# A change to a kernel

A Trainium2 kernel in Tile. Each change is traced through the code before it is run; then its result is given, and at the end why.

## The inputs

From the reference program:

~~~python
D_MODEL = 1024
BATCH = 1
SEQ = 512
DEPTH = 1
D_MIX = D_MODEL
SSM_WIDTH = D_MIX // 4
POOL_WIDTH = D_MIX // 4
ATT_WIDTH = D_MIX // 2
N_PROJ = SSM_WIDTH + POOL_WIDTH + 3 * ATT_WIDTH
SSM_GROUP = 16
SSM_GROUPS = SSM_WIDTH // SSM_GROUP
SSM_STATE = 64
SSM_DT_MIN = 1e-3
SSM_DT_MAX = 1e-1
POOL_WINDOWS = (2, 4, 8, 16)
POOL_GROUP = POOL_WIDTH // len(POOL_WINDOWS)
ATT_HEAD_DIM = 64
ATT_HEADS = ATT_WIDTH // ATT_HEAD_DIM
MOBA_BLOCK = 256
MOBA_TOPK = 3
MOBA_Q_CHUNK = 32
REL_BUCKETS = 32
REL_MAX_DIST = 128
MOE_GROUPS = 4
MOE_EXPERTS_PER_GROUP = 4
MOE_EXPERTS = MOE_GROUPS * MOE_EXPERTS_PER_GROUP
MOE_TOPK = 2
D_EXPERT = D_MODEL // 4
RMS_EPS = 1e-6
NEG_INF = -1e30
kernel_name = 'hybrid_s5_pool_moba_hmoe'
~~~

The reference program's inputs, by name, type and shape:

~~~text
x: float32 [1, 512, 1024]
rel_bias: float32 [32, 8]
norm1_g: float32 [1, 1024]
w_in: float32 [1, 1024, 2048]
ssm_a_re: float32 [1, 16, 64]
ssm_a_im: float32 [1, 16, 64]
ssm_log_dt: float32 [1, 16]
ssm_b_re: float32 [1, 16, 64, 16]
ssm_b_im: float32 [1, 16, 64, 16]
ssm_c_re: float32 [1, 16, 16, 64]
ssm_c_im: float32 [1, 16, 16, 64]
ssm_d: float32 [1, 256]
ssm_glu_w: float32 [1, 256, 256]
ssm_glu_b: float32 [1, 256]
pool_w: float32 [1, 4, 64, 64]
pool_b: float32 [1, 256]
pool_scale: float32 [1, 256]
w_out: float32 [1, 1024, 1024]
norm2_g: float32 [1, 1024]
moe_group_w: float32 [1, 1024, 4]
moe_group_b: float32 [1, 4]
moe_router_w: float32 [1, 4, 1024, 4]
moe_router_b: float32 [1, 4, 4]
moe_w_gate: float32 [1, 16, 1024, 256]
moe_w_up: float32 [1, 16, 1024, 256]
moe_w_down: float32 [1, 16, 256, 1024]
final_norm_g: float32 [1024]
~~~

## The kernel

This version passes the check below. Parts that the changes do not touch are left out, as marked.

~~~python
import math
from contextlib import ExitStack
import numpy as np
import concourse.bass as bass
import concourse.tile as tile
from concourse import bass_utils, mybir
F16 = mybir.dt.float16
F32 = mybir.dt.float32
I32 = mybir.dt.int32
U32 = mybir.dt.uint32
AF = mybir.ActivationFunctionType
ALU = mybir.AluOpType
AX = mybir.AxisListType
PSUM = bass.MemoryType.PSUM
DRAM = bass.MemoryType.DRAM
P = 128
D = 1024
S = 512
KD = D // P
NT = S // P
NPROJ = 2048
G = 16
GH = 8
NS = 64
H = 16
T = 8
NCH = S // T
HD = 64
NPAIR = 4
NB = 32
TW = 576
VW = TW + HD - 1
NE = 16
FE = 256
NEG = -1e30
EPS = 1e-6
SA = 16.0
SW = 256.0
ISC = 1.0 / (SA * SW)
PI = math.pi
CAPACITY = 96
STG = 5
LOW = -3.0e38
SP_COLS = 3 * GH + 4 * GH * H
C_ID = 0
C_TRI = P
C_IOTA = 2 * P
C_EBASE = C_IOTA + 4
C_EYE = C_EBASE + NE
C_W16 = C_EYE + H
C_WIN = C_W16 + NE
C_RC = C_WIN + 2
C_SPARE = C_RC + 32
C_TOK = C_SPARE + 2 * NT
C_ELIM = C_TOK + NT
C_COL = C_ELIM + NE
C_W = C_COL + P
LOG = None
OPT = dict(xg1=0, wr=6, dpc=0, fly=3, back=1, mtp=1, gu6=("xT",1), nxt=3, p15=("scatd",3), inflight=9, dpta=0.4, dpy=0, rawx=4, hold=(9,0,0), holdx=2, ux=0, load="b", rs=False, v0rank=2, v0pool=None, mr=0)
def _free(ap):
    n = 1
    for s in ap.shape[1:]:
        n *= s
    return n
def _bytes(ap):
    n = mybir.dt.size(ap.dtype)
    for s in ap.shape:
        n *= s
    return n
class _Engine:
    def __init__(self, flow, name, real, cost):
        self._flow, self._name, self._real, self._cost = flow, name, real, cost
    def __getattr__(self, op):
        f = getattr(self._real, op)
        def issue(*args, **kw):
            r = f(*args, **kw)
            out = kw["out"] if "out" in kw else args[0]
            self._flow.charge(self._name, op, *self._cost(op, out, args, kw))
            if LOG is not None:
                LOG.append((r.ins.name, self._name, op, self._flow.t))
            return r
        return issue
class Flow:
    GAP = 0.1
# ... lines 85 to 89 left out
        self.live = []
# ... lines 91 to 100 left out
        self.sp = _Engine(self, "sp", nc.sync, self._sp)
    @staticmethod
    def _pe(op, out, args, kw):
        n = _free(out)
        wide = mybir.dt.size(args[1].dtype) == 4
        if op == "transpose":
            t = n * (2 if wide else 1) / 2400
        else:
            t = max(n * 4, 480) / 2400 if wide else max(n, 60) / 2400
            if out.shape[0] <= 64:
                t *= 0.55
        return t + 0.003, None
    @staticmethod
    def _dve(op, out, args, kw):
        src = [x for x in list(args[1:]) + list(kw.values()) if hasattr(x, "shape")]
        n = max([_free(out)] + [_free(x) for x in src])
        ps = any(x.space == PSUM for x in [out] + src)
        fast = op in ("tensor_copy", "tensor_scalar") and not ps
        if op == "memset":
            return n / 1900 + 0.01, None
        if op == "reciprocal":
            n *= 6.1
        return (n * (0.5 if fast else 1.0) + (120 if ps else 65)) / 960, None
    def _act(self, op, out, args, kw):
        if op == "dma_start":
            return 0.06, _bytes(out) / 360e3
        t = (_free(args[1]) + 112) / 1200 + (0.09 if "bias" in kw or "accum_out" in kw else 0)
        f = args[2] if len(args) > 2 else None
        if f not in (None, AF.Copy, AF.Square) and f != self.table:
            self.table = f
            t += 1.28
        return t, None
    @staticmethod
    def _pool(op, out, args, kw):
        n = _free(out)
        if op == "indirect_dma_start":
            return 1.05, _bytes(kw["in_"]) / 360e3
        if op == "dma_start":
            return 1.0, _bytes(out) / 360e3
        if op == "tensor_tensor":
            return 0.1 + n * 0.0024, None
        if op == "memset":
            return 0.05 + n / 950, None
        return 0.1 + n * 0.0036, None
    @staticmethod
    def _sp(op, out, args, kw):
        return 0.06, _bytes(out) / 360e3
    def charge(self, eng, op, busy, dma):
        if eng != self.cur:
            self.t += self.GAP if self.cur == "pe" else 0.0
            self.cur = eng
        s = max(self.t, self.free.get(eng, 0.0))
        self.free[eng] = s + busy
        self.t = s + busy + (0.0 if eng == "pe" else self.GAP)
        if dma is not None:
            q = max(self.t + 1.2, self.free.get("dma", 0.0))
            self.free["dma"] = q + dma
            self.done = max(self.done, q + dma + 1.0)
    def sig(self, *names):
        self.sigs += [(n, False) for n in names]
    def sig_dma(self, *names):
        self.sigs += [(n, True) for n in names]
    def give(self, *toks):
        self.gives += [(k, False) for k in toks]
    def give_dma(self, *toks):
        self.gives += [(k, True) for k in toks]
    def tokens(self, name, n):
        self.tok.setdefault(name, []).extend([self.t] * n)
    def spawn(self, rank, gen):
        self.live.append([rank, gen, self.t, None])
    def _head(self, s):
        try:
            h = next(s[1])
        except StopIteration:
            return False
        s[3] = h if isinstance(h, tuple) else (h,)
        return True
# ... lines 178 to 234 left out
def hybrid_trunk_kernel(tc, a, out, cap=CAPACITY, dbg=None):
    nc = tc.nc
    ES = ExitStack
    CAP = cap
    NSLOT = NE * CAP
    NXT = OPT["nxt"]
    fl = Flow(nc)
    v, act, pe, pool, sp = fl.v, fl.act, fl.pe, fl.pool, fl.sp
    M = {}
    def dump(name, ap):
        if dbg is not None and name in dbg:
            nc.gpsimd.dma_start(dbg[name], ap)
# ... lines 247 to 249 left out
    dram = top.enter_context(tc.tile_pool(name="dram", bufs=1, space=DRAM))
    def pool_of(es, name, bufs=1, side="left"):
        return es.enter_context(tc.tile_pool(name=name, bufs=bufs, side=side, reuse_waits="tile"))
    x_scr = dram.tile([NSLOT + 2 * S, 2 * D], F16, name="x_scr")
    m_scr = dram.tile([NSLOT + 2 * S, 2], F32, name="m_scr")
    acc_scr = dram.tile([S + P, D], F32, name="acc_scr")
    kp_scr = dram.tile([H, G, 15 * H], F32, name="kp_scr")
    cov_scr = dram.tile([P, NE, NT], F32, name="cov_scr")
    t_scr = dram.tile([8, HD * (VW + 1)], F32, name="t_scr")
    phE, phP, phR, phQ, phA, phX = (ES() for _ in range(6))
    cst = pool_of(top, "cst")
    stage = pool_of(top, "stage", STG)
    bk = pool_of(phX, "bk")
    prep = pool_of(phP, "prep")
    GU = (("s0a", "s0b"), ("p4", "p5"), ("p0", "p1"), ("p8", "p9"), ("p10", "p11"), ("p2", "p7"), ("g6a", "g6b"))
    DN = ("s0d", "p6", "p12", "p13", "p3", "p14", "p15")
    def page(tag, shape, dt, name):
        src = M["s0"] if tag[0] == "s" else M["late"] if tag[0] == "g" else bk
        return src.tile(shape, dt, tag=tag, name=name)
    cpk = cst.tile([P, C_W], F32, name="cpk")
    ident = cpk[:, C_ID:C_ID + P]
    nhalf = cst.tile([P, 1], F32, name="nhalf")
    v.memset(nhalf, -0.5)
    hpi = cst.tile([P, 1], F32, name="hpi")
    v.memset(hpi, PI / 2)
    small = cst.tile([P, 6], F32, name="small")
    slot_i = cst.tile([P, NT, 2], I32, name="slot_i")
    cov = cst.tile([P, NE, NT], F32, name="cov")
    ss2 = cst.tile([P, NT, 2], F32, name="ss2")
    hot = cst.tile([P, NT, 2, NE], F16, name="hot")
    base16 = cst.tile([1, NE], F16, name="base16")
    tri16 = cst.tile([P, P], F16, name="tri16")
    one16 = cst.tile([P, P], F16, name="one16")
    zero = cst.tile([P, 512], F16, name="zero")
    cnt = cst.tile([P, 1], F32, name="cnt")
    flag = cst.tile([1, 1], I32, name="flag")
    psA = phA.enter_context(tc.tile_pool(name="psA", bufs=1, space=PSUM))
    BANKS = {"mm": 3, "at": 2, "tr": 2, "po": 1}
    for k_, n_ in BANKS.items():
        fl.tokens(k_, n_)
    def bank(tag, name):
        return psA.tile([P, 512], F32, tag=tag, name=name, bufs=BANKS[tag])
    gp_ = pool_of(phQ, "gp_", 1, "right")
    rw = gp_.tile([P, KD, 20], F32, name="rw")
    rbias = gp_.tile([P, 20], F32, name="rbias")
    pw_sb = gp_.tile([P, 2, P], F32, name="pw_sb")
    ap_ = pool_of(phE, "ap_", 1, "right")
    tb = ap_.tile([P, NPAIR, TW], F32, name="tb")
# ... lines 298 to 307 left out
    xs4 = cst.tile([P, 512], F32, name="xs4")
    xts = cst.tile([P, NXT, 2 * KD, CAP], F16, name="xts")
    PASSES = ((0, 0), (1, 0), (0, 1))
    def split(hi, lo, src, scale):
        act.activation(hi, src, AF.Copy, scale=scale)
        v.scalar_tensor_tensor(lo, src, scale, hi, ALU.mult, ALU.subtract)
    def split_steps(hi, lo, src, scale, on_pool, end):
        if on_pool:
            act.activation(src, src, AF.Copy, scale=scale)
            act.activation(hi, src, AF.Copy)
            yield "pool"
            pool.tensor_tensor(lo, src, hi, ALU.subtract)
        else:
            act.activation(hi, src, AF.Copy, scale=scale)
            yield "dve"
            v.scalar_tensor_tensor(lo, src, scale, hi, ALU.mult, ALU.subtract)
        end()
    def less_busy(margin):
        return fl.free.get("dve", 0.0) > max(fl.t, fl.free.get("pool", 0.0)) + margin
    g1 = gp_.tile([P, D], F32, tag="g", name="g1")
    spar = prep.tile([P, SP_COLS], F32, name="spar")
    sd = prep.tile([32, GH], F32, name="sd")
# ... lines 330 to 360 left out
    def stage_load(key, srcs, shape):
        st = stage.tile([P, 1024], F32, tag="stg", name="st_" + "_".join(str(k) for k in key))
        stv = st.rearrange("p (a b) -> p a b", a=shape[0])
        if len(srcs) == 1:
            sp.dma_start(stv, srcs[0])
        else:
            for i, p_ in enumerate(srcs):
                sp.dma_start(stv[:, i, :], p_)
        staged[key] = stv
        fl.sig_dma(key)
    UNITS = ("v0", "u", "q0", "k0", "p", "q1", "k1", "v1")
    COL0 = {"u": 0, "p": 256, "q0": 512, "q1": 768, "k0": 1024, "k1": 1280, "v0": 1536, "v1": 1792}
    def s_unit_loads():
        for i, u in enumerate(UNITS):
            src = a["w_in"][:, COL0[u]:COL0[u] + 256].rearrange("(k p) n -> p k n", p=P)
            for j in range(2):
                yield "sp", ((("xl", 1) if OPT["load"] in ("base", "c") else ("wl",0) if OPT["load"]=="a" and j and 0 else "wgo"),) if i == 0 else (("start", UNITS[i - 2]),) if i > 1 else (("xl", OPT["ux"]),), ("stg",)
                stage_load(("ld", u, j), [src[:, 4 * j:4 * j + 4, :]], [4, 256])
                if i == 0:
                    fl.sig(("wl", j))
    def staged_split(rank, key, hi, lo, on_pool, left, *sigs):
        def end():
            fl.give("stg")
            left[0] -= 1
            if not left[0]:
                fl.sig(*sigs)
        fl.spawn(rank, split_steps(hi, lo, staged.pop(key), SW, on_pool, end))
    def s_unit_splits():
        for i, u in enumerate(UNITS):
            left = [2]
            for j in range(2):
                yield "act", (("ld", u, j),) + (("rs",) if OPT["rs"] or i else ()), ("win",) if j == 0 else ()
                if j == 0:
                    wt[u] = page(f"p{12 + i % 2}", [P, 2, KD, 256], F16, "w_" + u)
                w = wt[u][:, :, 4 * j:4 * j + 4, :]
                staged_split(OPT["v0rank"] if i == 0 else 2, ("ld", u, j), w[:, 0], w[:, 1], less_busy(1.0) if i or OPT["v0pool"] is None else OPT["v0pool"], left, ("w", u))
    def s_norm1(t):
        yield "act", (("x", t), "g1") + (("cpk",) if OPT["load"] == "base" else ())
        junk = xs4.bitcast(F16)
        ss, ms, rs = (prep.tile([P, 1], F32, name=f"{n}{t}") for n in ("ss", "ms", "rs"))
# ... lines 401 to 416 left out
    def s_norm1_out(t, q, pt):
        yield "act"
        pv = pt.rearrange("p (i n) -> p i n", i=4)
        split(hT[0][:, q * 4:q * 4 + 4, t * P:(t + 1) * P],
              hT[1][:, q * 4:q * 4 + 4, t * P:(t + 1) * P], pv, SA)
        fl.give("tr")
        fl.sig(("hT", t, q))
    HT = tuple(("hT", t, q) for t in range(NT) for q in range(2))
    are, aim, ldt = (spar[:, i * GH:(i + 1) * GH] for i in range(3))
# ... lines 426 to 429 left out
    def sm():
        n_small[0] += 1
        return prep.tile([P, GH], F32, tag=f"sm{n_small[0]}", name=f"sm{n_small[0]}")
    def shaped(t, shape):
        n = 1
        for s_ in shape:
            n *= s_
        t = t[:, :n]
        if len(shape) == 2:
            t = t.rearrange("p (a b) -> p a b", a=shape[0])
        if len(shape) == 3:
            t = t.rearrange("p (a b c) -> p a b c", a=shape[0], b=shape[1])
        return t
    def cmul(rr, ii, ar, ai, br, bi, shape, neg=False):
        t_ = shaped(tmp_d, shape)
        v.tensor_tensor(t_, ai, bi, ALU.mult)
        v.tensor_tensor(rr, ar, br, ALU.mult)
        v.tensor_tensor(rr, rr, t_, ALU.subtract)
        v.tensor_tensor(t_, ai, br, ALU.mult)
        v.tensor_tensor(ii, ar, bi, ALU.mult)
        v.tensor_tensor(ii, ii, t_, ALU.add)
    def cmul_p(rr, ii, ar, ai, br, bi, shape, nai=None, nbi=None):
        t_ = shaped(tmp_p, shape)
        tt = pool.tensor_tensor
        tt(t_, ai, bi, ALU.mult)
        tt(rr, ar, br, ALU.mult)
        tt(rr, rr, t_, ALU.subtract)
        tt(t_, ai if nai is None else nai, br, ALU.mult)
        tt(ii, ar, bi if nbi is None else nbi, ALU.mult)
        tt(ii, ii, t_, ALU.add)
    def bc3(x2, n):
        return x2.unsqueeze(2).to_broadcast([P, GH, n])
    pw = prep.tile([P, 2, 9, GH], F32, name="pw")
    bb = prep.tile([P, 2, GH, H], F32, name="bb")
    eph = (s1a[:, 0:512].rearrange("p (g c) -> p g c", g=GH), s1b[:, 1152:1664].rearrange("p (g c) -> p g c", g=GH))
    epn = prep.tile([P, 2, GH, NCH], F32, name="epn")
    nrm2 = prep.tile([P, GH, NCH], F32, name="nrm2")
    r8t = prep.tile([P, GH, NCH], F32, name="r8t")
# ... lines 468 to 470 left out
    bbd = prep.tile([P, 2, GH, 2, H], F32, name="bbd")
    dk = prep.tile([32, GH, H], F32, name="dk")
# ... lines 473 to 528 left out
    def s_prep_b():
        def bj(x):
            return x.unsqueeze(2).to_broadcast([P, GH, T, H])
        def pj(r):
            return pw[:, r, 0:T, :].rearrange("p j g -> p g j").unsqueeze(3).to_broadcast([P, GH, T, H])
        t_ = shaped(tmp_d, [GH, T, H])
        for (r, x, y, op) in ((0, 0, 1, ALU.subtract), (1, 1, 0, ALU.add)):
# ... lines 536 to 538 left out
            bl = prep.tile([P, GH, T, H], F32, tag="bl", name=f"bl{r}")
# ... lines 540 to 559 left out
        for _ in range(3):
# ... lines 561 to 591 left out
    def s_prep_c():
# ... lines 593 to 596 left out
        ncim = prep.tile([P, GH, H], F32, name="ncim")
        npw = prep.tile([P, T + 1, GH], F32, name="npw")
        act.activation(ncim, cim, AF.Copy, scale=-1.0)
        act.activation(npw, pw[:, 1], AF.Copy, scale=-1.0)
        def gj(x, j0, j1):
            return x[:, j0:j1, :].rearrange("p j g -> p g j").unsqueeze(3).to_broadcast([P, GH, j1 - j0, H])
        def gh_(x, n):
            return x.unsqueeze(2).to_broadcast([P, GH, n, H])
# ... lines 605 to 620 left out
        kt = prep.tile([32, GH, T, H], F32, tag="bl", name="kt")
# ... lines 622 to 682 left out
    def s_clear():
        for r in range(0, NSLOT + 2 * S, P):
            yield "sp", ("zero", ("start", "k0"))
            sp.dma_start(x_scr[r:r + P, :].rearrange("p (j c) -> p j c", c=512),
                         zero.unsqueeze(1).to_broadcast([P, 4, 512]))
        yield "sp"
        sp.dma_start(acc_scr[S:S + P, :].rearrange("r (j c) -> r j c", c=256),
                     zero.bitcast(F32).unsqueeze(1).to_broadcast([P, 4, 256]))
        sp.dma_start(m_scr[0:NSLOT, :], a["meta0"])
# ... lines 692 to 705 left out
    def mm_chunks(lst, n=8):
        for i in range(0, len(lst), n):
            yield "pe"
            for f in lst[i:i + n]:
                f()
# ... lines 711 to 728 left out
    def u_out(q, pu):
        yield "act"
        act.activation(u_sb["t"][:, :, q * 2:q * 2 + 2, :].rearrange("p g j h -> p j g h"),
                       pu.rearrange("p (j g h) -> p j g h", j=2, g=G), AF.Copy, scale=ISC)
        fl.give("mm")
        fl.sig(("u", q))
    def unit_cm(w, u):
        for m in range(2):
            yield "pe", (), ("mm",)
            ps = bank("mm", f"ps_{u}{m}")
            lst = []
            for ip, (sh, sw_) in enumerate(PASSES):
                for k in range(KD):
                    lst.append(lambda sh=sh, sw_=sw_, k=k, ip=ip: pe.matmul(
                        ps, w[:, sw_, k, m * P:(m + 1) * P], hT[sh][:, k, :],
                        start=(ip == 0 and k == 0), stop=(ip == 2 and k == KD - 1)))
            yield from mm_chunks(lst, 6)
            fl.spawn(1, cm_out(ps, u, m))
    def cm_out(ps, u, m):
        yield "act", (), ("plp",) if u == "p" else ()
        if u[0] in "qk":
            b = int(u[1])
            i, sc = (0, ISC * HD ** -0.5) if u[0] == "q" else (1, ISC)
            act.activation(qk[b][:, i, m, :], ps, AF.Copy, scale=sc)
            fl.give("mm")
            fl.sig((u[0], 2 * b + m))
        else:
            yield from pool_out(ps, m)
    def unit_v(w, b):
        for t in range(NT):
            yield "pe", (("hT", t, 0), ("hT", t, 1)), ("mm",)
            ps = bank("mm", f"ps_v{b}{t}")
            lst = []
            for ip, (sh, sw_) in enumerate(PASSES):
                for k in range(KD):
                    lst.append(lambda sh=sh, sw_=sw_, k=k, ip=ip: pe.matmul(
                        ps[:, 0:256], hT[sh][:, k, t * P:(t + 1) * P], w[:, sw_, k, :],
                        start=(ip == 0 and k == 0), stop=(ip == 2 and k == KD - 1)))
            yield from mm_chunks(lst, 12)
            fl.spawn(1, v_out(ps, b, t))
    def v_out(ps, b, t):
        yield "act"
        act.activation(v_sb[:, t, b * 256:(b + 1) * 256], ps[:, 0:256], AF.Copy, scale=ISC)
        fl.give("mm")
        fl.sig(("v", b, t))
    def s_ssm():
        XT = {"wa": xs_[0], "wb": xs_[1], "zt": xs_[2], "U": xs_[3], "glw": xs4}
        def sw(shape, tag):
            n = "abcd"[:len(shape) - 1]
            return XT[tag].rearrange(f"p ({' '.join(n)}) -> p {' '.join(n)}",
                                     **{c: k for c, k in zip(n, shape[1:])})
        yield "pe", HT
        U = sw([P, G, NCH], "U")
# ... lines 782 to 819 left out
        L = NCH - 1
        sv = sw([P, 2, GH, NCH], "wb")
        def unwind(r, x, y, op):
            eng = v if r else pool
            yield "dve" if r else "pool"
            eng.memset(sv[:, r, :, 0:1], 0.0)
            t_ = zt[:, r]
            eng.tensor_tensor(sv[:, r, :, 1:], s_[:, 0, :, :L], epn[:, x, :, :L], ALU.mult)
            eng.tensor_tensor(t_[:, :, :L], s_[:, 1, :, :L], epn[:, y, :, :L], ALU.mult)
            eng.tensor_tensor(sv[:, r, :, 1:], sv[:, r, :, 1:], t_[:, :, :L], op)
            fl.sig(("sprev", r))
# ... lines 831 to 857 left out
        for q, py in enumerate(pys):
# ... lines 859 to 872 left out
        sig = sw([P, 2, S], "wb")
# ... lines 874 to 893 left out
    PAD = 16
    def pool_out(ps, m):
        pp = scr_a[:, 0:528]
        sa = scr_a[:, 528:1056]
# ... lines 898 to 901 left out
        def add(o, x, y):
            pool.tensor_tensor(o, x, y, ALU.add)
# ... lines 904 to 942 left out
    def s_attend(tiles):
        while tiles:
            m, hp = tiles.pop(0)
            W = P * (m + 1)
            for b in range(2):
                qt = 2 * m + b
                yield "pe", (("q", hp), ("k", hp), "tb"), ("at",) if b else ("at", "pts")
                if b == 0:
                    pts = ap_.tile([P, NT, 2, P], F32, tag="pts", name=f"pts{m}_{hp}", bufs=2)
# ... lines 952 to 958 left out
                one = lambda n: ap_.tile([P, 1], F32, tag=n, name=f"{n}{m}_{hp}_{b}", bufs=4)
                yield "dve", (), ("pr",)
                pr = ap_.tile([P, S], F32, tag="pr", name=f"pr{m}_{hp}_{b}", bufs=3)
# ... lines 962 to 992 left out
    ATT = tuple(("att", m, hp) for m in range(NT) for hp in range(NPAIR))
    wo_t, x2_t, R_ = {}, {}, {}
    def s_wo_loads():
        for nh in range(2):
            cols = slice(nh * 512, (nh + 1) * 512)
            for kk in range(4):
                need = ((("att", NT - 1, 1),) if kk < 2 else (("lde", 3, 0, 1),)) if nh else (("start", "q1"),)
                yield "sp", need, ("stg",)
                rows = a["w_out"][kk * 256:(kk + 1) * 256, cols]
                if kk == 0:
                    src = rows.rearrange("(g q h) n -> q g h n", q=2, h=H)
                    stage_load(("ldo", nh, kk), [src[0], src[1]], [2, 512])
                else:
                    stage_load(("ldo", nh, kk), [rows.rearrange("(k p) n -> p k n", p=P)], [2, 512])
    def s_wo_splits():
        half = tuple(("att", m, hp) for m in range(NT) for hp in range(2))
        free = {(0, 0): ("cl", ("pool", 0), ("pool", 1), "bv"), (0, 1): (), (1, 0): half, (1, 1): ("wo_a",)}
        tags = {(0, 0): "p2", (0, 1): "p3", (1, 0): "p7", (1, 1): "p2"}
        for nh in range(2):
            for kk in range(4):
                kh = kk // 2
                yield "act", (("ldo", nh, kk),) + free[nh, kh]
                if kk % 2 == 0:
                    wo_t[nh, kh] = page(tags[nh, kh], [P, 2, 4, 512], F16, f"wo{nh}_{kh}")
                w = wo_t[nh, kh][:, :, 2 * (kk % 2):2 * (kk % 2) + 2, :]
                staged_split(2, ("ldo", nh, kk), w[:, 0], w[:, 1], less_busy(1.0), [1], ("wo", nh, kk))
    g2_t = {}
    def s_wo_rest():
        yield "sp", ("ssm",)
        for t in range(NT):
# ... lines 1023 to 1025 left out
            if t == 0:
                g2_t["g"] = gp_.tile([P, D], F32, tag="g", name="g2")
# ... lines 1028 to 1062 left out
    def x2_out(m, nh, px):
        yield "dve", (("xr", m), "rest")
        xs = x2_t[m][:, nh * 512:(nh + 1) * 512]
        v.scalar_tensor_tensor(xs, px, ISC, xs, ALU.mult, ALU.add)
        fl.give("mm")
        fl.sig(("x2", m, nh))
        yield "act"
        act.activation(xs4, xs, AF.Square, accum_out=ss2[:, m, nh:nh + 1])
        fl.sig(("ssq", m, nh))
    def s_norm2(m):
        yield "pool", ("R", ("x2", m, 0)), ("R",)
        xg = M["R"].tile([P, D], F32, tag="xg", name=f"xg{m}", bufs=3)
        hl = M["R"].tile([P, D], F32, tag="hl", name="hl") if m == NT - 1 else x2_t[m]
        hl = hl.bitcast(F16).rearrange("p (a b) -> p a b", a=2)
        R = R_[m] = {"xg": xg, "hl": hl}
        pool.tensor_tensor(xg[:, 0:512], x2_t[m][:, 0:512], g2_t["g"][:, 0:512], ALU.mult)
        fl.sig(("xg", m, 0))
        for nh in range(2):
# ... lines 1081 to 1084 left out
            if nh == 0:
                h2T = R["h2T"] = M["R"].tile([P, KD, P], F32, tag="h2T", name=f"h2T{m}")
# ... lines 1087 to 1095 left out
    F_ = {}
    pads = cst.tile([P, 4 * NT], F32, name="pads")
    mt_ = cst.tile([P, NT, 2, 2], F32, name="mt_")
    def scatter(m, dst, src, i):
        pool.memset(pads[:, len(scat):len(scat) + 1], 0.0)
        ins = pool.indirect_dma_start(
            out=dst[:, :], out_offset=bass.IndirectOffsetOnAxis(ap=slot_i[:, m, i:i + 1], axis=0),
            in_=src, in_offset=None)
        for o_ in scat:
            tc.declare_no_dep(ins.ins, o_.ins, reason="rows are distinct")
        scat.append(ins)
    def s_route(m):
        xg, hl, h2T = (R_[m][k] for k in ("xg", "hl", "h2T"))
        if m == 0:
            M["sm"] = M["R"].tile([P, NT, 192], F32, name="sm_r")
            M["sel"] = M["R"].tile([P, NT, CAP], F16, name="sel")
        used = [0]
        def R(n, w_):
            used[0] += w_
            F_[n] = M["sm"][:, :, used[0] - w_:used[0]]
            return M["sm"][:, m, used[0] - w_:used[0]]
        yield "pool", (("ssq", m, 0), ("ssq", m, 1))
        ms, rs, rs16 = R("ms", 1), R("rs", 1), R("rs16", 1)
        pool.tensor_tensor(ms, ss2[:, m, 0:1], ss2[:, m, 1:2], ALU.add)
        pool.tensor_scalar(ms, ms, 1.0 / D, EPS, ALU.mult, ALU.add)
        pool.tensor_tensor(rs, ms, nhalf, ALU.pow)
        pool.tensor_scalar(rs16, rs, SA, None, ALU.mult)
        fl.spawn(3, hl_out(m, hl, xg, rs16))
        yield "pe", (("h2T", m, 0), ("h2T", m, 1)), ("at",)
# ... lines 1125 to 1128 left out
        if m == NT - 1:
            fl.sig("logits")
        w4, w16 = cpk[:, C_IOTA:C_IOTA + 4], cpk[:, C_W16:C_W16 + NE]
        yield "dve"
        lg = R("lg", 20)
        v.scalar_tensor_tensor(lg, pl_[:, 0:20], rs, rbias, ALU.mult, ALU.add)
        fl.give("at")
        gm, kg, mg = R("gm", 1), R("kg", 4), R("mg", 4)
        yield "dve"
        v.tensor_reduce(gm, lg[:, 0:4], AX.X, ALU.max)
        yield "dve"
        v.scalar_tensor_tensor(kg, lg[:, 0:4], gm, w4, ALU.is_equal, ALU.mult)
        gk, ms16, m8 = R("gk", 1), R("ms16", 16), R("m8", 8)
        yield "dve"
        v.tensor_reduce(gk, kg, AX.X, ALU.max)
        yield "dve"
        v.tensor_scalar(mg, kg, gk, -1.0, ALU.is_equal, ALU.add)
        yield "dve"
        v.scalar_tensor_tensor(ms16.rearrange("p (g e) -> p g e", g=4),
# ... lines 1148 to 1151 left out
        k1, k2, kk1, kk2 = R("k1", 16), R("k2", 16), R("kk1", 1), R("kk2", 1)
        oh1, oh2 = hot[:, m, 0, :], hot[:, m, 1, :]
        yield "dve"
        v.scalar_tensor_tensor(k1, ms16, m8[:, 0:1], w16, ALU.is_equal, ALU.mult)
        v.scalar_tensor_tensor(k2, ms16, m8[:, 1:2], w16, ALU.is_equal, ALU.mult)
        yield "dve"
        v.tensor_reduce(kk1, k1, AX.X, ALU.max)
        yield "dve"
        v.tensor_scalar(oh1, k1, kk1, None, ALU.is_equal)
        yield "dve"
        v.scalar_tensor_tensor(k2, oh1, -100.0, k2, ALU.mult, ALU.add)
        yield "dve"
        v.tensor_reduce(kk2, k2, AX.X, ALU.max)
        yield "dve"
        v.tensor_scalar(oh2, k2, kk2, None, ALU.is_equal)
        fl.sig(("hot", m))
        fl.t += OPT["dpc"]
        yield "pe", tuple(("hot", i) for i in range(m)), ("at",)
        pc = bank("at", f"pc{m}")
        pe.matmul(pc[:, 0:NE], one16[0:1, :], base16, start=True, stop=False)
        for t in range(m + 1):
            for i in range(2):
                pe.matmul(pc[:, 0:NE], tri16 if t == m else one16, hot[:, t, i, :], start=False,
                          stop=(t == m and i == 1))
        if m < NT - 1:
            yield "dve"
        ok, sl, jk, sv = R("ok", 16), R("sl", 16), R("jk", 32), R("sv", 2)
        jk = jk.rearrange("p (i e) -> p i e", i=2)
        v.tensor_tensor(ok, pc[:, 0:NE], cpk[:, C_ELIM:C_ELIM + NE], ALU.is_ge)
        yield "dve"
        v.scalar_tensor_tensor(sl, ok, 8192.0, pc[:, 0:NE], ALU.mult, ALU.add)
# ... lines 1183 to 1185 left out
        v.tensor_tensor(first, oh1[:, 0:1], oh2[:, 0:1], ALU.add)
        v.scalar_tensor_tensor(M["sel"][:, m], cpk[:, C_COL:C_COL + CAP], sl[:, 0:1],
                           first.to_broadcast([P, CAP]), ALU.is_equal, ALU.mult)
        fl.spawn(0, s_gather(m, hl))
        yield "dve"
        v.tensor_tensor(jk, hot[:, m], sl.unsqueeze(1).to_broadcast([P, 2, NE]), ALU.mult)
        yield "dve"
        v.tensor_reduce(sv, jk, AX.X, ALU.add)
        yield "dve"
        v.tensor_tensor(slot_i[:, m, :], sv, cpk[:, C_SPARE + 2 * m:C_SPARE + 2 * m + 2], ALU.min)
        if m == NT - 1:
            fl.spawn(0, s_count())
        yield "pool", (("hl", m),)
        for i in range(2):
            scatter(m, x_scr, hl.rearrange("p a b -> p (a b)"), i)
        fl.sig_dma(("scatd", m))
        fl.sig(("scat", m))
        dump(f"slot_{m}", slot_i[:, m, :])
    def s_count():
        yield "pe", (), ("at",)
        pc = bank("at", "pcnt")
        for i in range(NT):
            for j in range(2):
                pe.matmul(pc[:, 0:NE], one16, hot[:, i, j, :], start=(i == 0 and j == 0),
                          stop=(i == NT - 1 and j == 1))
        yield "dve"
# ... lines 1212 to 1216 left out
    def s_gather(m, hl):
# ... lines 1218 to 1222 left out
        for c in range(2 * KD):
            pe.matmul(M["gb"][c // 4][:, (c % 4) * CAP:(c % 4 + 1) * CAP], flat[:, c * P:(c + 1) * P],
                      M["sel"][:, m], start=(m == 0 and c % 4 == 0), stop=(m == NT - 1 and c % 4 == 3))
        fl.sig(("gather", m))
        if m == NT - 1:
            xT = xT_[0] = expert_in(0)
            for i, b in enumerate(M["gb"]):
                yield "dve" if i % 2 else "act"
                (v.tensor_copy if i % 2 else act.copy)(xT[:, 4 * i:4 * i + 4, :],
                                                       b[:, 0:4 * CAP].rearrange("p (c n) -> p c n", c=4))
            fl.give("mm", "mm", "mm", "po")
            fl.sig(("xT", 0))
    def expert_in(e):
        return xts[:, e % NXT, :, 0:CAP]
    def s_gates():
        lg, gm, m8, ok = (F_[n] for n in ("lg", "gm", "m8", "ok"))
        ge, gs, dn, co = (M["sm"][:, :, a_:b_] for a_, b_ in ((150, 155), (155, 156), (156, 157), (160, 192)))
        co = co.rearrange("p t (i e) -> p t i e", i=2)
        yield "dve"
        v.tensor_tensor(ge[:, :, 0:4], lg[:, :, 0:4], gm.to_broadcast([P, NT, 4]), ALU.subtract)
        v.tensor_tensor(ge[:, :, 4:5], m8[:, :, 1:2], m8[:, :, 0:1], ALU.subtract)
        v.tensor_copy(mt_[:, :, :, 0], cpk[:, C_TOK:C_TOK + NT].unsqueeze(2).to_broadcast([P, NT, 2]))
        yield "act"
        act.activation(ge, ge, AF.Exp)
# ... lines 1247 to 1253 left out
        yield "dve"
        v.tensor_tensor(co, hot, mt_[:, :, :, 1:2].to_broadcast([P, NT, 2, NE]), ALU.mult)
        v.tensor_tensor(co[:, :, 0], co[:, :, 0], co[:, :, 1], ALU.add)
        v.tensor_tensor(cov.rearrange("p e t -> p t e"), co[:, :, 0], ok, ALU.mult)
        fl.sig("routed")
    def s_meta_out():
        for m in range(NT):
            yield "pool"
            for i in range(2):
                scatter(m, m_scr, mt_[:, m, i, :], i)
        fl.sig_dma("meta")
    def hl_out(m, hl, xg, rs16):
        def cols(t):
            return t.rearrange("p (k c) -> p k c", k=KD)
        src = xg.rearrange("p (c k) -> p k c", k=KD)
        if m < NT - 1:
            yield "act", (("acc", m),)
            act.activation(cols(hl[:, 0]), src, AF.Copy, scale=rs16)
            yield "dve"
            v.scalar_tensor_tensor(cols(hl[:, 1]), src, rs16, cols(hl[:, 0]), ALU.mult, ALU.subtract)
        else:
            yield "act", (("h2T", m, 0), ("h2T", m, 1))
# ... lines 1276 to 1279 left out
            yield "pool", (("scat", m - 1),)
            pool.tensor_tensor(lo[:, 0:3], src[:, 0:3], hi[:, 0:3], ALU.subtract)
            yield "dve"
            v.tensor_tensor(lo[:, 3:], src[:, 3:], hi[:, 3:], ALU.subtract)
        fl.give("R")
        fl.sig(("hl", m))
    def s_acc():
        for m in range(NT):
            yield "sp", (("x2", m, 0), ("x2", m, 1))
            sp.dma_start(acc_scr[m * P:(m + 1) * P, :], x2_t[m])
            fl.sig_dma(("acc", m))
    we = {}
    RAW = (5,)
    GU_FREE = ("prep", "s1", ("end", "v1"), "ATT", ("wo_end", 1), ("wo_end", 1), OPT["gu6"])
    DN_FREE = ("prep", "s1", ("end", "k1"), ("end", "v1"), ("wo_end", 0), ("gather", 1), OPT["p15"])
    def source(e, i, j):
        if i < 2:
            w = a[("moe_w_gate", "moe_w_up")[i]][e]
            return w.rearrange("(p k) f -> p k f", k=KD)[:, 4 * j:4 * j + 4, :]
        return a["moe_w_down"][e].rearrange("(p k) n -> p k n", k=2)[:, j:j + 1, :]
    def s_raw_loads():
        for e, i in ((5, 2), (5, 0), (5, 1)):
            yield "sp", ((DN_FREE if i == 2 else GU_FREE)[e],) + ((("xTi", OPT["rawx"]),) if i < 2 else ())
            if i == 0:
                we[e, 0] = [page(t, [P, 4, 2 * FE], F32, f"gu{e}_{k}") for k, t in enumerate(GU[e])]
            if i == 2:
                we[e, 1] = page(DN[e], [P, 2, D], F32, f"dn{e}")
            for j in range(2):
                dst = we[e, 1][:, j:j + 1, :] if i == 2 else we[e, 0][j][:, :, i * FE:(i + 1) * FE]
                sp.dma_start(dst, source(e, i, j))
            fl.sig_dma(("we", e, i))
    def weights():
        for e in range(NE):
            if e not in RAW:
                for i in ((2, 0, 1) if e in (3, 4, 5) else (0, 1, 2)):
                    yield e, i
    def s_exp_loads():
        fl.tokens("fly", OPT["fly"])
        for e, i in weights():
            for j in range(2):
                need = ("ring",) if e < 8 else (("dstart", e - 7),)
                if (e, i, j) >= OPT["hold"] and e < 8:
                    need += (("xTi", OPT["holdx"]),)
                if e == 3 and i < 2:
                    need += (("ldo", 1, 1 + 2 * i),)
                yield "sp", need, ("stg", "fly")
                stage_load(("lde", e, i, j), [source(e, i, j)], [1, D] if i == 2 else [4, FE])
                fl.give_dma("fly")
    def s_exp_splits():
        for e, i in weights():
            n, free, end = (len(DN), DN_FREE, "dend") if i == 2 else (len(GU), GU_FREE, "dstart")
            left = [2]
            for j in range(2):
                yield "act", (("lde", e, i, j), free[e] if e < n else (end, e - n))
                if i == 0 and j == 0:
                    we[e, 0] = [page(t, [P, KD, 2 * FE], F16, f"gu{e}_{k}") for k, t in enumerate(GU[e % n])]
                if i == 2 and j == 0:
                    we[e, 1] = page(DN[e % n], [P, 2, 2, D], F16, f"dn{e}")
                if i < 2:
                    w = [t[:, 4 * j:4 * j + 4, i * FE:(i + 1) * FE] for t in we[e, 0]]
                else:
                    w = [we[e, 1][:, k, j:j + 1, :] for k in range(2)]
                staged_split(8, ("lde", e, i, j), w[0], w[1], e < 8 and less_busy(1.0), left, ("we", e, i))
    B = {}
    def s_xt():
        fl.tokens("xT", NXT - 1)
        for e in range(1, NE):
            yield "sp", tuple(("scatd", m) for m in range(NT)), ("xT",)
            xT_[e] = expert_in(e)
            sp.dma_start_transpose(xT_[e], x_scr[e * CAP:(e + 1) * CAP, :])
            fl.sig(("xTi", e))
            fl.sig_dma(("xT", e))
    def s_gate_up():
        for e in range(NE):
            if e in RAW:
                yield "dve", (("xT", e),)
                xf = B["ex"].tile([P, KD, CAP], F32, tag="xf", name=f"xf{e}", bufs=1)
                v.tensor_tensor(xf, xT_[e][:, 0:KD], xT_[e][:, KD:], ALU.add)
            yield "pe", (("xT", e), ("we", e, 0), ("we", e, 1)), ("pg",)
            gu = we[e, 0]
            pg = B["ps"].tile([P, 512], F32, tag="pg", name=f"pg{e}", bufs=2)
            if e in RAW:
                for k in range(KD):
                    if k == 4:
                        yield "pe"
                    pe.matmul(pg[0:CAP, :], xf[:, k, :], gu[k // 4][:, k % 4, :],
                              start=(k == 0), stop=(k == KD - 1))
            i = 0
            for (sh, sw_) in () if e in RAW else PASSES:
                if i:
                    yield "pe"
                for k in range(KD):
                    pe.matmul(pg[0:CAP, :], xT_[e][:, sh * KD + k, :], gu[sw_][:, k, :],
                              start=(i == 0), stop=(i == 3 * KD - 1))
                    i += 1
            fl.give("xT")
            fl.spawn(0, s_down(e, pg))
    def s_down(e, pg):
        ex_p, ps = B["ex"], B["ps"]
        yield "act", (), ("ex",)
        si = xs4[:, (e % 2) * FE:(e % 2 + 1) * FE]
        sc = 1.0 / SA if e in RAW else ISC
        act.activation(si[0:CAP, :], pg[0:CAP, 0:FE], AF.Silu, scale=sc)
        yield "dve"
        ac = si
        v.scalar_tensor_tensor(ac[0:CAP, :], pg[0:CAP, FE:2 * FE], sc, si[0:CAP, :], ALU.mult, ALU.mult)
        fl.give("pg")
        fl.t += OPT["dpta"]
        yield "pe", (), ("pta",)
        pt = ps.tile([P, 512], F32, tag="pta", name=f"pta{e}", bufs=2)
        acv = ac.rearrange("p (c k) -> p k c", k=2)
        for k in range(2):
            pe.transpose(pt[:, k * CAP:(k + 1) * CAP], acv[0:CAP, k, :], ident[0:CAP, 0:CAP])
        yield "act"
        aT = ex_p.tile([P, 2, 2, CAP], F16, tag="aT", name=f"aT{e}")
        ptv = pt[:, 0:2 * CAP].rearrange("p (k c) -> p k c", k=2)
        if e in RAW:
            aT = aT.rearrange("p a k c -> p (a k c)").bitcast(F32).rearrange("p (k c) -> p k c", k=2)
# ... lines 1398 to 1401 left out
        fl.t += OPT["dpy"]
        yield "pe", (("we", e, 2),), ("py", "py", "ys")
        fl.sig(("dstart", e))
        ys = ex_p.tile([P, D], F32, tag="ys", name=f"ys{e}")
        dn_ = we[e, 1]
        for nh in range(2):
            if nh:
                yield "pe"
            py = ps.tile([P, 512], F32, tag="py", name=f"py{e}_{nh}", bufs=4)
            if e in RAW:
                for k in range(2):
                    pe.matmul(py[0:CAP, :], aT[:, k, :], dn_[:, k, nh * 512:(nh + 1) * 512],
                              start=(k == 0), stop=(k == 1))
            i = 0
            for (sh, sw_) in () if e in RAW else PASSES:
                for k in range(2):
                    pe.matmul(py[0:CAP, :], aT[:, sh, k, :], dn_[:, sw_, k, nh * 512:(nh + 1) * 512],
                              start=(i == 0), stop=(i == 5))
                    i += 1
            fl.spawn(0, y_out(e, nh, py, ys))
        fl.give("ex")
        fl.sig(("dend", e))
    def s_meta():
        yield "pool" if OPT["mtp"] else "sp", ("meta", "B")
        mt = B["ex"].tile([P, NE, 2], F32, tag="mt", name="mt", bufs=1)
        (pool if OPT["mtp"] else sp).dma_start(mt[0:CAP], m_scr[0:NSLOT, :].rearrange("(e c) w -> c e w", c=CAP))
        fl.sig_dma("mt")
        yield "dve", ("mt",)
        B["tok"] = B["ex"].tile([P, NE], I32, tag="tok", name="tok", bufs=1)
        B["cw"] = B["ex"].tile([P, NE], F32, tag="cw", name="cw", bufs=1)
        v.tensor_copy(B["tok"][0:CAP], mt[0:CAP, :, 0])
        v.tensor_scalar(B["cw"][0:CAP], mt[0:CAP, :, 1], ISC, None, ALU.mult)
        fl.sig("cw")
        yield "sp", (("lde", NE - 1, 2, 1),), ("stg",)
        B["gf"] = stage.tile([P, D], F32, tag="stg", name="gf")
        sp.dma_start(B["gf"], a["final_norm_g"].to_broadcast([P, D]))
    def y_out(e, nh, py, ys):
        o_ = ys[0:CAP, nh * 512:(nh + 1) * 512]
        if nh == 0:
            yield "dve", ("cw",)
            v.tensor_scalar(o_, py[0:CAP, :], B["cw"][0:CAP, e:e + 1], None, ALU.mult)
            fl.give("py")
            fl.sig(("y0", e))
        else:
            yield "act", (("y0", e), "cw")
            act.activation(o_, py[0:CAP, :], AF.Copy, scale=B["cw"][0:CAP, e:e + 1])
            fl.give("py")
            yield "pool"
            pool.indirect_dma_start(
                out=acc_scr[:, :], out_offset=bass.IndirectOffsetOnAxis(ap=B["tok"][0:CAP, e:e + 1], axis=0),
                in_=ys[0:CAP, :], in_offset=None, compute_op=ALU.add)
            fl.give("ys")
    phB, ph0 = ES(), ES()
    def s_memory():
        yield "mem", ("dm", "epn", "sprev")
        phP.close()
        M["s0"] = pool_of(ph0, "s0")
        fl.sig("prep", "ring")
        yield "mem", ("ssm", ("end", "u"))
        fl.sig("s1")
        yield "mem", ATT
        phE.close()
        M["R"] = pool_of(phR, "R", 1, "right")
        fl.sig("R", "ATT")
        yield "mem", ("routed", ("xT", 0))
        if OPT["back"]:
            fl.t = fl.ev["xT", 0]
        phR.close()
        phQ.close()
        phA.close()
        M["late"] = pool_of(phB, "late", 1, "right")
        B["ex"] = pool_of(phB, "ex", 2, "right")
        B["ps"] = phB.enter_context(tc.tile_pool(name="psB", bufs=1, space=PSUM, reuse_waits="tile"))
        for k_, n in (("pg", 2), ("pta", 2), ("py", 4), ("ex", 2), ("ys", 2)):
            fl.tokens(k_, n)
        fl.sig("B")
    tiles = [(m, hp) for m in range(NT) for hp in range(2)] + [(m, hp) for m in range(NT) for hp in range(2, 4)]
# ... lines 1479 to 1491 left out
    for _ in range(3):
# ... lines 1493 to 1512 left out
    v, act, pe, pool, sp = nc.vector, nc.scalar, nc.tensor, nc.gpsimd, nc.sync
    def rstd(pl, src, name, junk):
        ss = pl.tile([P, 1], F32, name="ss" + name)
        act.activation(junk, src, AF.Square, accum_out=ss)
        ms = pl.tile([P, 1], F32, name="ms" + name)
        pool.tensor_scalar(ms, ss, 1.0 / D, EPS, ALU.mult, ALU.add)
        rs = pl.tile([P, 1], F32, name="rs" + name)
        pool.tensor_tensor(rs, ms, nhalf, ALU.pow)
        return rs
    rv = nc.values_load(flag[:1, :1], min_val=0, max_val=S)
    with tc.If(rv > CAP):
        with tc.tile_pool(name="fb", bufs=1) as fb, tc.tile_pool(name="psF", bufs=2, space=PSUM) as psF:
            sp.dma_start(cov_scr, cov)
            hTf = fb.tile([P, KD, S], F32, name="hTf")
            hf = fb.tile([P, 2 * D], F16, name="hf")
            hs = fb.tile([P, D], F32, name="hs")
            for t in range(NT):
                pool.indirect_dma_start(
                    out=hf, out_offset=None, in_=x_scr[:, :],
                    in_offset=bass.IndirectOffsetOnAxis(ap=slot_i[:, t, 0:1], axis=0))
                v.tensor_tensor(hs, hf[:, 0:D], hf[:, D:], ALU.add)
                v.tensor_scalar(hs, hs, 1.0 / SA, None, ALU.mult)
                for k in range(KD):
                    pt = psF.tile([P, 512], F32, tag="pf", name=f"pf{t}_{k}")
                    pe.transpose(pt[:, 0:P], hs[:, k * P:(k + 1) * P], ident)
                    v.tensor_copy(hTf[:, k, t * P:(t + 1) * P], pt[:, 0:P])
            xaf = fb.tile([P, NT, D], F32, name="xaf")
            for t in range(NT):
                sp.dma_start(xaf[:, t, :], acc_scr[t * P:(t + 1) * P, :])
            wgf = fb.tile([P, 2, KD, FE], F32, name="wgf")
            wdf = fb.tile([P, 2, D], F32, name="wdf")
            cvf = fb.tile([P, NT], F32, name="cvf")
            sgf = fb.tile([P, S], F32, name="sgf")
            aTf = fb.tile([P, 2, S], F32, name="aTf")
            with tc.For_i(0, NE, 1) as ei:
                for i, nm in enumerate(("moe_w_gate", "moe_w_up")):
                    sp.dma_start(wgf[:, i], a[nm][bass.ds(ei, 1)].rearrange("o (p k) f -> p (o k) f", p=P))
                sp.dma_start(wdf, a["moe_w_down"][bass.ds(ei, 1)].rearrange("o (k p) n -> p (o k) n", p=P))
                sp.dma_start(cvf, cov_scr[:, bass.ds(ei, 1), :].rearrange("p o t -> p (o t)"))
                for f in range(2):
                    pgs = []
                    for i in range(2):
                        pg = psF.tile([P, 512], F32, tag=f"pg{i}", name=f"pgf{f}_{i}")
                        for k in range(KD):
                            pe.matmul(pg, wgf[:, i, k, f * P:(f + 1) * P], hTf[:, k, :],
                                      start=(k == 0), stop=(k == KD - 1))
                        pgs.append(pg)
                    act.activation(sgf, pgs[0], AF.Silu)
                    v.tensor_tensor(aTf[:, f, :], pgs[1], sgf, ALU.mult)
                for t in range(NT):
                    for nh in range(2):
                        py = psF.tile([P, 512], F32, tag="pf", name=f"pyf{t}_{nh}")
                        for f in range(2):
                            pe.matmul(py, aTf[:, f, t * P:(t + 1) * P], wdf[:, f, nh * 512:(nh + 1) * 512],
                                      start=(f == 0), stop=(f == 1))
                        xs = xaf[:, t, nh * 512:(nh + 1) * 512]
                        v.scalar_tensor_tensor(xs, py, cvf[:, t:t + 1], xs, ALU.mult, ALU.add)
            for t in range(NT):
                sp.dma_start(acc_scr[t * P:(t + 1) * P, :], xaf[:, t, :])
    with tc.tile_pool(name="fin", bufs=NT) as fin:
        for t in range(NT):
            xt = fin.tile([P, D], F32, tag="xt", name=f"xt{t}")
            sp.dma_start(xt, acc_scr[t * P:(t + 1) * P, :])
            jf = fin.tile([P, D], F16, tag="jf2", name=f"jf2_{t}")
            rs = rstd(fin, xt, f"z{t}", jf)
            v.scalar_tensor_tensor(xt, xt, rs, B["gf"], ALU.mult, ALU.mult)
            sp.dma_start(out[t * P:(t + 1) * P, :], xt)
    top.close()
def _buckets(rel):
    n = np.maximum(rel, 0)
    nf = np.maximum(n, 1).astype(np.float32)
    large = 16 + (np.log(nf / np.float32(16)) / np.float32(math.log(8.0)) * np.float32(16)).astype(np.int32)
    large = np.minimum(large, NB - 1)
    return np.where(n < 16, n, large)
def layouts(i, cap=CAPACITY):
    f = {k: np.asarray(x) for k, x in i.items()}
    r = {"x": f["x"].reshape(S, D), "rel_bias": f["rel_bias"],
         "norm1_g": f["norm1_g"].reshape(1, D), "norm2_g": f["norm2_g"].reshape(1, D),
         "final_norm_g": f["final_norm_g"].reshape(1, D),
         "w_in": f["w_in"].reshape(D, NPROJ), "w_out": f["w_out"].reshape(D, D),
         "moe_w_gate": f["moe_w_gate"].reshape(NE, D, FE), "moe_w_up": f["moe_w_up"].reshape(NE, D, FE),
         "moe_w_down": f["moe_w_down"].reshape(NE, FE, D)}
    def gpp(x):
        return x.reshape(GH, 2, NS).transpose(1, 2, 0).reshape(P, GH)
    def gph(x):
        return x.reshape(GH, 2, NS, H).transpose(1, 2, 0, 3).reshape(P, GH * H)
# ... lines 1599 to 1624 left out
    c[0:32, C_EYE:C_EYE + H] = np.tile(np.eye(H), (2, 1))
    c[:, C_SPARE:C_SPARE + 2 * NT] = NE * cap + np.arange(2 * S).reshape(2 * NT, P).T
    c[:, C_COL:C_COL + P] = np.arange(P)
    c[:, C_ELIM:C_ELIM + NE] = cap * (np.arange(NE) + 1)
    c[:, C_TOK:C_TOK + NT] = np.arange(S).reshape(NT, P).T
    c[:, C_W16:C_W16 + NE] = NE - np.arange(NE)
    for g, win in enumerate((2, 4, 8, 16)):
        rows = slice((g % 2) * 64, (g % 2) * 64 + 64)
        c[rows, C_WIN + g // 2] = 1.0 / win
        c[rows, C_RC + (g // 2) * 16:C_RC + (g // 2) * 16 + 16] = 1.0 / np.minimum(np.arange(16) + 1, win)
    r["cpk"] = c
    r["meta0"] = np.stack([S + np.arange(NE * cap) % cap, np.zeros(NE * cap)], axis=1).astype(np.float32)
    oh = np.zeros((NB + 1, VW), np.float32)
# ... lines 1638 to 1641 left out
def kernel(**inputs):
# ... lines 1643 to 1646 left out
    for name, x in layouts(inputs).items():
        arrays[f"in_{name}_dram"] = x
        aps[name] = nc.dram_tensor(f"in_{name}_dram", x.shape, mybir.dt.from_np(x.dtype), kind="ExternalInput").ap()
    out = nc.dram_tensor("out_0_dram", (1, S, D), F32, kind="ExternalOutput").ap()
# ... lines 1651 to 1655 left out
~~~

## The check

Each version is built for the chip and then run in the instruction-level simulator with its race detector on. The run must end, and the outputs must be finite and agree with the reference within bounds. A version can fail by a data race, a semaphore race, a deadlock, NaN or inf, wrong values, a read of memory that it has not written, or a refusal by the build. The simulator fills memory that was never written with NaN and refuses most reads of bytes that still belong to an earlier tile. Tile gives a tile its slot at its first write; tiles of one tag take their slots in the order in which the code first writes them, while other ready work may be reordered; a deadlock over slots is found when the kernel is built. The race detector takes semaphore waits and drains, with what follows from them, as order. Queue order serves between TensorE's matmuls and transposes, except in the row-tile case below; on another engine it does not order a compute instruction's write after an earlier compute instruction's read, whatever the distance. It also counts as data races, when nothing orders them, two engines on one PSUM bank and 32-partition quadrant, reads included; two matmuls from different row tiles of one tiling mode into one bank and quadrant; and two Pool instructions in which different Q7 cores both read or both write the same 16 partitions, the cores being counted from each operand's start partition. A wait on an engine's compute instruction covers its earlier compute instructions. Most reads of SBUF or PSUM bytes last written under another tensor's name are refused, padding included.

## Change 1, to the kernel above

~~~diff
--- before.py
+++ after.py
@@ -1432,9 +1432,36 @@
         v.tensor_copy(B["tok"][0:CAP], mt[0:CAP, :, 0])
         v.tensor_scalar(B["cw"][0:CAP], mt[0:CAP, :, 1], ISC, None, ALU.mult)
         fl.sig("cw")
+        for t in range(NT):
+            yield "dve", (("we", 5, 1),)
+            if t == 0:
+                hot_e = B["ex"].tile([P, KD, CAP], F32, tag="xf", name="hot_e", bufs=1)
+                B["hot"] = hot_e.rearrange("p k c -> p (k c)")
+            v.tensor_scalar(B["hot"][0:CAP, t * P:(t + 1) * P], cpk[0:CAP, C_COL:C_COL + P],
+                            mt[0:CAP, NE - 1, 0:1], -float(t * P), ALU.subtract, ALU.is_equal)
+        fl.sig("hot_e")
         yield "sp", (("lde", NE - 1, 2, 1),), ("stg",)
         B["gf"] = stage.tile([P, D], F32, tag="stg", name="gf")
         sp.dma_start(B["gf"], a["final_norm_g"].to_broadcast([P, D]))
+        for t in range(NT):
+            yield "sp", (("y1", NE - 2),), ("stg",)
+            xt[t] = stage.tile([P, D], F32, tag="stg", name=f"xt{t}")
+            sp.dma_start(xt[t], acc_scr[t * P:(t + 1) * P, :])
+            fl.sig_dma(("xt", t))
+    xt = {}
+    def s_last(ys):
+        for t in range(NT):
+            for nh in range(2):
+                yield "pe", ("hot_e",) + ((("y0", NE - 1),) if nh == 0 else (("y1", NE - 1),)), ("py",)
+                pf = B["ps"].tile([P, 512], F32, tag="py", name=f"pf{t}_{nh}", bufs=4)
+                pe.matmul(pf, B["hot"][0:CAP, t * P:(t + 1) * P], ys[0:CAP, nh * 512:(nh + 1) * 512],
+                          start=True, stop=True)
+                fl.spawn(0, last_sum(t, nh, pf))
+    def last_sum(t, nh, pf):
+        yield "dve", (("xt", t),)
+        xs = xt[t][:, nh * 512:(nh + 1) * 512]
+        v.tensor_tensor(xs, pf, xs, ALU.add)
+        fl.give("py")
     def y_out(e, nh, py, ys):
         o_ = ys[0:CAP, nh * 512:(nh + 1) * 512]
         if nh == 0:
@@ -1446,11 +1473,16 @@
             yield "act", (("y0", e), "cw")
             act.activation(o_, py[0:CAP, :], AF.Copy, scale=B["cw"][0:CAP, e:e + 1])
             fl.give("py")
+            if e == NE - 1:
+                fl.sig(("y1", e))
+                fl.spawn(0, s_last(ys))
+                return
             yield "pool"
             pool.indirect_dma_start(
                 out=acc_scr[:, :], out_offset=bass.IndirectOffsetOnAxis(ap=B["tok"][0:CAP, e:e + 1], axis=0),
                 in_=ys[0:CAP, :], in_offset=None, compute_op=ALU.add)
             fl.give("ys")
+            fl.sig(("y1", e))
     phB, ph0 = ES(), ES()
     def s_memory():
         yield "mem", ("dm", "epn", "sprev")
@@ -1536,9 +1568,6 @@
                     pt = psF.tile([P, 512], F32, tag="pf", name=f"pf{t}_{k}")
                     pe.transpose(pt[:, 0:P], hs[:, k * P:(k + 1) * P], ident)
                     v.tensor_copy(hTf[:, k, t * P:(t + 1) * P], pt[:, 0:P])
-            xaf = fb.tile([P, NT, D], F32, name="xaf")
-            for t in range(NT):
-                sp.dma_start(xaf[:, t, :], acc_scr[t * P:(t + 1) * P, :])
             wgf = fb.tile([P, 2, KD, FE], F32, name="wgf")
             wdf = fb.tile([P, 2, D], F32, name="wdf")
             cvf = fb.tile([P, NT], F32, name="cvf")
@@ -1565,18 +1594,14 @@
                         for f in range(2):
                             pe.matmul(py, aTf[:, f, t * P:(t + 1) * P], wdf[:, f, nh * 512:(nh + 1) * 512],
                                       start=(f == 0), stop=(f == 1))
-                        xs = xaf[:, t, nh * 512:(nh + 1) * 512]
+                        xs = xt[t][:, nh * 512:(nh + 1) * 512]
                         v.scalar_tensor_tensor(xs, py, cvf[:, t:t + 1], xs, ALU.mult, ALU.add)
-            for t in range(NT):
-                sp.dma_start(acc_scr[t * P:(t + 1) * P, :], xaf[:, t, :])
     with tc.tile_pool(name="fin", bufs=NT) as fin:
         for t in range(NT):
-            xt = fin.tile([P, D], F32, tag="xt", name=f"xt{t}")
-            sp.dma_start(xt, acc_scr[t * P:(t + 1) * P, :])
             jf = fin.tile([P, D], F16, tag="jf2", name=f"jf2_{t}")
-            rs = rstd(fin, xt, f"z{t}", jf)
-            v.scalar_tensor_tensor(xt, xt, rs, B["gf"], ALU.mult, ALU.mult)
-            sp.dma_start(out[t * P:(t + 1) * P, :], xt)
+            rs = rstd(fin, xt[t], f"z{t}", jf)
+            v.scalar_tensor_tensor(xt[t], xt[t], rs, B["gf"], ALU.mult, ALU.mult)
+            sp.dma_start(out[t * P:(t + 1) * P, :], xt[t])
     top.close()
 def _buckets(rel):
     n = np.maximum(rel, 0)
~~~

### Trace

1. The diff, hunk by hunk.
 - `s_meta`: four DVE steps, gated on `("we", 5, 1)`, write `hot_e` (pool `ex`, tag `xf`, bufs=1, [128,8,96] F32). After `gf`, four loads `xt[t]` go into tag `stg`, gated on `("y1", 14)`.
 - New `s_last`, `last_sum`: eight F32 matmuls into tag `py`, then a DVE add into `xt[t]`.
 - `y_out`: expert 15 no longer scatters to `acc_scr`; it signals `y1` and spawns `s_last`. Other experts signal `y1` after their scatter.
 - Fallback: `xaf` with its loads and stores goes, and `xt[t]` takes its place.
 - Final loop: the reload of `xt` goes.

2. Values of the one-hot. `v.tensor_scalar(..., cpk[0:CAP, C_COL:...], mt[0:CAP, NE - 1, 0:1], -float(t * P), ALU.subtract, ALU.is_equal)` gives (col − tok) == −128t. For t=0 that is tok=col, for t=2 tok=256+col, for t=3 tok=384+col up to 511. Empty slots hold S + c%96, at least 512, so they match nothing. The pointer scalar is fp32 in SBUF with 96 partitions and the other scalar is an immediate; both are legal. Integers below 2^24 are exact.

3. Matmul shapes. lhsT is `B["hot"][0:96, 128 columns]`, rhs is `ys[0:96, 512]`, output [128,512] F32, one 2 KiB bank. 768 columns exist and 512 are used, all written by the four trips. start and stop are both True, so the group stands alone. `ys` rows 0..95 are written by both halves of `y_out` under that name. Legal, and finite times 0 stays finite.

4. `py` tokens. Four exist; `s_down` takes two, and each `y_out` half gives one before expert 15's `return`. `s_last` takes one per matmul and `last_sum` gives it back. Trips 1 to 4 fill four slots, trip 5 waits on a DVE add that needs only `xt[0]`. This closes. Not giving `ys` for expert 15 matters to nobody, as no expert 16 asks.

5. `stg` slots. STG=5. `gf` waits for `("lde", 15, 2, 1)`, the last staged weight load, so every weight tile precedes it in code. `gf` plus `xt[0..3]` is exactly 5; every split gives its token in `end()`. The five stay live to the end and nobody asks for a sixth in the printed lines. Closed.

6. Do the `xt` loads see all accumulations? They are emitted after `fl.sig(("y1", 14))`, which follows expert 14's scatter with `compute_op=ALU.add`. Tile tracks the DRAM tile `acc_scr`, so the load waits for the scatters emitted before it. Expert 13's scatter was spawned about one expert earlier at the same rank 0; only a strange schedule would emit it later. Expert 15's contribution comes through `pf`.

7. Fallback. It previously loaded `acc_scr` after all scatters; `xt[t]` now holds the same sum, since `last_sum` adds expert 15. `stage` is still open. The store and reload that go carried only the same data. The `If` writes `xt[t]`, and the final loop reads it under that name. Fine.

8. The `xf` slot. Tag `xf` in `ex` has bufs=1. Two tiles now use it: `xf5` in `s_gate_up` (`if e in RAW`, RAW=(5,)) and `hot_e`. Which is written first in the code's order? If `xf5`, `hot_e` takes over after expert 5's gate matmuls and all is well. If `hot_e`, its last readers are the `s_last` matmuls, which need `ys15`. `ys15` reuses a slot of tag `ys` (bufs 2) released by the chain of experts 13, 11, 9, 7, 5, and expert 5 needs `xf5`, which needs the slot of `hot_e`. That is a cycle.

9. Does `("we", 5, 1)` put `hot_e` after `xf5`? It is signalled by `fl.sig_dma(("we", e, i))` in `s_raw_loads`, when the up-weight load of expert 5 lands. That load needs `("wo_end", 1)` and `("xTi", OPT["rawx"])`, that is `("xTi", 4)`. Nothing in it depends on `xf5`; `xf5` in turn is gated on `("xT", 5)` and on `s_gate_up` having walked through e=4. The two are ordered only by the estimated time.

10. The times. `fl.tokens("xT", NXT - 1)` gives two tokens: xT1 and xT2 go at once, xT3 after gate_up 0, xT4 after gate_up 1, xT5 after gate_up 2. So `("xTi", 4)` comes right after gate_up 1. Then the raw loads issue four 512 KiB DMAs, 1.46 us each by `_bytes/360e3`, about 5.8 us, behind at most three flying stage loads (`fly=3`, 4.4 us) plus 1.2 and 1.0 fixed: about 12 us. Transposes add a little.

11. `xf5` in the same clock: after gate_up 1 come gate_ups 2, 3 and 4, each 24 matmuls of 512/2400+0.003 = 0.216 us, 5.2 us, with the downs of 1, 2 and 3 between them at 12 × 0.216 = 2.6 us each. That is about 23 us. PE has these weights early, since experts 0 to 4 load against `ring` and pages free before the expert phase.

12. So `("we", 5, 1)` fires some 10 us before `s_gate_up` reaches e=5. `s_meta` is by then past `fl.sig("cw")`: `mt` needs only `meta` and `B`. Its DVE step is then ready, and DVE has little to do in that phase (one scalar product and one `y_out` half per expert). The selection loop of `run` is left out, so a rule that holds it back 10 us cannot be excluded, but no printed line does so.

13. Space: `hot_e` has the shape of `xf5` and shares its slot, so `ex` does not grow. `jf` and `fin` shrink. No concern.

14. Weighing. Values, shapes, tokens and DRAM order close. The riskiest point is the single `xf` slot: the gate chosen is the arrival of expert 5's weights, not expert 5's use of `xf`. By the printed costs `hot_e` is first written before `xf5` and held until after expert 15, so the build would be expected to find a slot deadlock. The remaining doubt is the unseen scheduler order; if it emits `xf5` first, the version should pass.

Verdict before the run: it deadlocks (chance of passing: 32 in 100).

### Result

The version deadlocked.

~~~text
DeadlockException: Deadlock detected!
Tile xf5_3336 (needed by I-3337, InstTensorTensor from kernel.py::76) is waiting for a slot of tag 'xf' of pool 'ex' (bufs=1); all of that tag's slots are held by hot_e_3228.
Tile st_lde_9_0_1_3358 (needed by I-3359, InstDMACopy from kernel.py::76) is waiting for a slot of tag 'stg' of pool 'stage' (bufs=5); all of that tag's slots are held by st_lde_8_1_0_3265, st_lde_8_1_1_3296, st_lde_8_2_0_3310, st_lde_8_2_1_3333, st_lde_9_0_0_3354.
If the tiles on a line above must be live at the same time, raise bufs= for their tag or give some of them another tag.
  line 1676, in kernel: with tile.TileContext(nc) as tc:
~~~

## Trying a fix

Steps 8 to 12 found this fault. In the message, `hot_e_3228` holds the only `xf` slot that `xf5_3336` needs; five staged loads of experts 8 and 9 then fill `stg`, where `st_lde_9_0_1_3358` waits. `hot_e` must wait for expert 5's use: `("dstart", 5)`.

~~~diff
--- before.py
+++ after.py
@@ -1434,5 +1434,5 @@
         fl.sig("cw")
         for t in range(NT):
-            yield "dve", (("we", 5, 1),)
+            yield "dve", (("dstart", 5),)
             if t == 0:
                 hot_e = B["ex"].tile([P, KD, CAP], F32, tag="xf", name="hot_e", bufs=1)
~~~

`("dstart", 5)` is signalled in `s_down(5)`, spawned only after `xf5` is written and its eight matmuls are emitted. `hot_e` then follows the last reader, and nothing of experts 5 to 14 needs it. Tag `stg` ends with `gf` and four `xt` tiles, exactly 5. No space is added. The remaining risk is a second fault in the new tail, such as a clash over the name `xt` in left-out lines. Chance of passing: 86 in 100.

The patched version passed the check.

The run confirms that the patch cures the fault for the check; the patched version was not run on a chip. The step order is no longer left to estimated time. It gives up building `hot_e` before expert 5's down step, while experts 2 to 4 compute. A signal after `fl.give("xT")` in `s_gate_up` is another place, as is a tag of its own at 3072 bytes per partition. Neither was run.

## Why change 1 failed

The rule comes from the check's text: a tile takes its slot at its first write, and one tag's tiles in code order. Before the change `xf5` was the only tile of its tag, so its single slot needed no gate. `hot_e` needs one that puts its first write after that of `xf5` in code order, because its release depends on work that needs `xf5`. The patch's signal comes later still, after the matmuls that read `xf5`, which is enough but more than this order asks.

On a chip. The build stops while the instructions are being ordered, so no program exists and nothing reaches a chip.

The trace in hindsight. Steps 8 to 12 decided it and hold in that: the gate was the weights' arrival. Two side remarks are false. Step 12, "one scalar product and one `y_out` half per expert", omits the splits: for experts from 8 on every lo half runs on DVE through `split_steps`, six of 1024 columns per expert, (1024+65)/960 = 1.13 us each, about 6.8 us. Step 13, "`jf` and `fin` shrink": `jf` keeps its shape and dtype; only `xt` leaves `fin`. The result settles the doubt of steps 12 and 14 about the left-out selection loop: it did not hold `hot_e` back. The patched version has the same values, tokens and loads, so those closures stand in the simulator.

To carry over. When a new tile joins a tag, follow what must run before it is released. If that needs another tile of the tag and no other slot will come free for it, the code must write the other tile first, and the gate must follow from that write or from a later step, not merely from the arrival of that tile's companion data.
